# A change to a kernel

A Trainium2 kernel in Tile. Each change is traced through the code before it is run; then its result is given, and at the end why.

## The inputs

From the reference program:

~~~python
D_MODEL = 1024
BATCH = 1
SEQ = 1024
DEPTH = 1
D_MIX = D_MODEL
HEAD_DIM = 64
D_ATTN = D_MIX // 2
N_HEADS = D_ATTN // HEAD_DIM
D_CONV = D_MIX - D_ATTN
D_IN = 3 * D_ATTN + 2 * D_CONV
CONV_WIDTH = 31
DILATED_BRANCHES = ((128, 1), (512, 4), (2048, 16))
ATTN_BLOCK = 128
N_GROUPS = 4
EXPERTS_PER_GROUP = 8
N_EXPERTS = N_GROUPS * EXPERTS_PER_GROUP
TOP_K_INNER = 2
D_EXPERT = D_MODEL // 2
MOE_BLOCK = 256
NORM_EPS = 1e-6
N_MOD = 6
kernel_name = "hybrid_dilated_attn_conformer_hmoe"
_drawn_inputs = setup_inputs
def setup_inputs(seed: int = 0) -> dict:
    key = jax.random.key(seed)
    ks = jax.random.split(key, 24)
    f32 = jnp.float32
    nrm = lambda k, shape, s: jax.random.normal(k, shape, f32) * s
    L = DEPTH
    return {
        "x": nrm(ks[0], (BATCH, SEQ, D_MODEL), 1.0),
        "c": nrm(ks[1], (BATCH, D_MODEL), 1.0),
        "w_mod": nrm(ks[2], (L, D_MODEL, N_MOD * D_MODEL), 0.5 * D_MODEL ** -0.5),
        "b_mod": nrm(ks[3], (L, N_MOD * D_MODEL), 0.01),
        "g_norm1": 1.0 + nrm(ks[4], (L, D_MODEL), 0.02),
        "w_in": nrm(ks[5], (L, D_MODEL, D_IN), D_MODEL ** -0.5),
        "conv_w": nrm(ks[6], (L, CONV_WIDTH, D_CONV), CONV_WIDTH ** -0.5),
        "conv_b": nrm(ks[7], (L, D_CONV), 0.01),
        "conv_ln_g": 1.0 + nrm(ks[8], (L, D_CONV), 0.02),
        "conv_ln_b": nrm(ks[9], (L, D_CONV), 0.01),
        "w_out": nrm(ks[10], (L, D_MIX, D_MODEL), D_MIX ** -0.5),
        "g_norm2": 1.0 + nrm(ks[11], (L, D_MODEL), 0.02),
        "w_router_group": nrm(ks[12], (L, D_MODEL, N_GROUPS), D_MODEL ** -0.5),
        "b_router_group": nrm(ks[13], (L, N_GROUPS), 0.01),
        "w_router_expert": nrm(ks[14], (L, D_MODEL, N_EXPERTS), D_MODEL ** -0.5),
        "b_router_expert": nrm(ks[15], (L, N_EXPERTS), 0.01),
        "w_exp_gate": nrm(ks[16], (L, N_EXPERTS, D_MODEL, D_EXPERT), D_MODEL ** -0.5),
        "w_exp_up": nrm(ks[17], (L, N_EXPERTS, D_MODEL, D_EXPERT), D_MODEL ** -0.5),
        "w_exp_down": nrm(ks[18], (L, N_EXPERTS, D_EXPERT, D_MODEL), D_EXPERT ** -0.5),
        "g_final": 1.0 + nrm(ks[19], (D_MODEL,), 0.02),
    }
def setup_inputs(seed=0):
    import zlib
    import numpy as np
    out = dict(_drawn_inputs(seed))
    spreads = {}
    factors = {'b_mod': 4.584,
     'g_norm1': 8.0,
     'conv_b': 8.0,
     'conv_ln_g': 8.0,
     'conv_ln_b': 8.0,
     'g_norm2': 5.574,
     'b_router_group': 8.0,
     'b_router_expert': 8.0,
     'g_final': 2.834}
    for name, (base, spread) in spreads.items():
        noise = np.random.default_rng([zlib.crc32(name.encode()), seed]).standard_normal(out[name].shape)
        drawn = base * np.exp(spread * noise) if base else spread * noise
        out[name] = __import__('jax').numpy.asarray(drawn.astype(out[name].dtype))
    for name, factor in factors.items():
        out[name] = (out[name] * factor).astype(out[name].dtype)
    return out
~~~

## The kernel

This version passes the check below. Parts that the changes do not touch are left out, as marked.

~~~python
import math
from contextlib import ExitStack
import numpy as np
import concourse.bass as bass
import concourse.tile as tile
from concourse import mybir
from concourse._compat import with_exitstack
F32 = mybir.dt.float32
F32R = mybir.dt.float32r
I32 = mybir.dt.int32
AF = mybir.ActivationFunctionType
OP = mybir.AluOpType
AX = mybir.AxisListType
PSUM = bass.MemoryType.PSUM
DRAM = bass.MemoryType.DRAM
T = 1024
D = 1024
H = 8
E = 32
F = 512
CW = 31
P = 128
EPS = 1e-6
NEG = 1e30
HUGE = 3.4e38
BIG = 8192.0
NOV = 16
NS = 4
MR0 = 3
LO = 8
XP = 18
NEARLY = 3
C0, C1 = 2, 3
LAG = 1
QC = 512
KD = (6, 6, 6, 5)
GC = 256
GUP = None
DP = None
@with_exitstack
def trunk_kernel(ctx, tc, x, c, w_mod, b_mod, g_norm1, w_in, conv_w, conv_b, conv_ln_g, conv_ln_b,
# ... lines 42 to 45 left out
    out = out[0]
    w_mod = w_mod[0]
    w_in = w_in[0]
    conv_w = conv_w[0]
    w_out = w_out[0]
    w_gate, w_up, w_down = w_gate[0], w_up[0], w_down[0]
    consts = ctx.enter_context(tc.tile_pool(name="consts", bufs=1))
    raw = ctx.enter_context(tc.tile_pool(name="raw", bufs=2))
    dram = ctx.enter_context(tc.tile_pool(name="dram", bufs=1, space=DRAM))
    h2d = dram.tile([T, D], F32, name="h2d")
    ybuf = dram.tile([2 * T, D], F32, name="ybuf")
    x1d = dram.tile([T, D], F32, name="x1d")
    modd = dram.tile([4, D], F32, name="modd")
    def load(src):
        t = raw.tile([P, 8, 512], F32, name="raw")
        nc.sync.dma_start(t, src)
        return t
    ident = consts.tile([P, P], F32, name="ident")
    nc.sync.dma_start(ident, cst[:, 0:P])
    ones = consts.tile([P, P], F32, name="ones")
    nc.vector.memset(ones, 1.0)
    mhalf = consts.tile([P, 8], F32, name="mhalf")
    nc.vector.memset(mhalf, -0.5)
    sel = consts.tile([P, 7], F32, name="sel")
    nc.vector.memset(sel, 0.0)
    nc.vector.memset(sel[:, 3:4], 1.0)
    epsc = consts.tile([P, 1], F32, name="epsc")
    nc.vector.memset(epsc, EPS)
    cT = consts.tile([P, 8], F32, name="cT")
    nc.sync.dma_start(cT, c[0].rearrange("(p k) -> p k", k=8))
    ca = consts.tile([P, 8], F32, name="ca")
    nc.scalar.activation(ca, cT, AF.Silu)
    bm = consts.tile([P, 2, 8], F32, name="bm")
    nc.scalar.dma_start(bm, b_mod[0, 0:2 * D].rearrange("(c p k) -> p c k", c=2, k=8))
    g1 = consts.tile([P, 8], F32, name="g1")
    nc.sync.dma_start(g1, g_norm1[0].rearrange("(p k) -> p k", k=8))
    a1 = consts.tile([P, 8], F32, name="a1")
    s1 = consts.tile([P, 8], F32, name="s1")
    def rstd_of(pool, ss, n, scale):
        r = pool.tile([P, n], F32, name="rstd")
        nc.gpsimd.tensor_scalar(r, ss, scale, EPS, op0=OP.mult, op1=OP.add)
        nc.gpsimd.tensor_tensor(r, r, mhalf[:, :n], op=OP.pow)
        return r
    def gp(out, a, b, op):
        nc.gpsimd.tensor_tensor(out, a, b, op=op)
    def split(hi, lo, src, he=None):
        if he is None:
            nc.scalar.copy(hi, src)
        else:
            he.tensor_copy(hi, src)
        nc.vector.tensor_sub(lo, src, hi.bitcast(F32))
    hTp = tc.alloc_tile_pool(name="hTp", bufs=1, side="right")
    hT = [hTp.tile([P, 8, T], F32R, name=f"hT{i}") for i in range(2)]
    wp = tc.alloc_tile_pool(name="wp", bufs=2, side="right")
    xp = tc.alloc_tile_pool(name="xp", bufs=4, side="right")
    ps1 = tc.alloc_tile_pool(name="ps1", bufs=5, space=PSUM)
    psT = tc.alloc_tile_pool(name="psT", bufs=3, space=PSUM)
    def pbank(pool, name="pb", shape=(P, 512)):
        return pool.tile(list(shape), F32, name=name)
    nmod = [0]
    def mod_acc(chunk, half):
        c0 = chunk * D + half * 512
        w = (xp if nmod[0] % 2 else raw).tile([P, 8, 512], F32, name="raw", bufs=2)
        kd = KD[nmod[0]]
        nmod[0] += 1
        nc.sync.dma_start(w, w_mod[:, c0:c0 + 512].rearrange("(p k) f -> p k f", k=8))
        acc = xp.tile([P, 512], F32, name="macc", bufs=2)
        nc.vector.tensor_scalar(acc, w[:, 0, :], ca[:, 0:1], None, op0=OP.mult)
        for k in range(1, kd):
            nc.vector.scalar_tensor_tensor(acc, w[:, k, :], ca[:, k:k + 1], acc, op0=OP.mult, op1=OP.add)
        return w, acc, kd
    macc, mw = {}, {}
    def mod_late(i):
        if i >= 16:
            return
        chunk, c0 = (2, 4, 3, 5)[i // 4], (i % 4) * 256
        w = modp.tile([P, 8, 256], F32, name="wm")
        nc.gpsimd.dma_start(w, w_mod[:, chunk * D + c0:chunk * D + c0 + 256].rearrange("(p k) f -> p k f", k=8))
        mw[i] = w
    def mod_sum(i):
        w = mw[i]
        acc = modp.tile([P, 256], F32, name="macc", bufs=5)
        gp(w, w, ca[:, :, None].to_broadcast([P, 8, 256]), OP.mult)
        for n in (4, 2):
            gp(w[:, 0:n, :], w[:, 0:n, :], w[:, n:2 * n, :], OP.add)
        gp(acc, w[:, 0, :], w[:, 1, :], OP.add)
        macc[i] = acc
    def mod_row(g):
        row = modp.tile([P, 256], F32, name="macc", bufs=5)[0:4, :]
        chunk = (2, 4, 3, 5)[g]
        nc.sync.dma_start(row, b_mod[0, chunk * D:chunk * D + D].rearrange("(a b) -> a b", b=256))
        pm = pbank(psV)
        for i in range(4):
            nc.tensor.matmul(pm[0:4, 0:256], sel[:, 3 - i:7 - i], macc[4 * g + i], start=(i == 0), stop=(i == 3))
        nc.vector.tensor_add(row, pm[0:4, 0:256], row)
        nc.sync.dma_start(modd[g].rearrange("(a b) -> a b", b=256), row)
    xn = {}
    def xload(tt):
        xt = xp.tile([P, D], F32, name="xt", bufs=4)
        nc.sync.dma_start(xt, x[tt * P:(tt + 1) * P, :])
        return xt
    def xnorm(tt, xt):
        ss = xp.tile([P, 1], F32, name="ss")
        t = xp.tile([P, D], F32, name="xn")
        nc.scalar.activation(t, xt, AF.Square, accum_out=ss)
        r = rstd_of(xp, ss, 1, 1.0 / D)
        nc.vector.tensor_scalar(t, xt, r, None, op0=OP.mult)
        xn[tt] = t
    for tt in range(4):
        xnorm(tt, xload(tt))
    for chunk, dst in ((1, a1), (0, s1)):
        pm = pbank(psT)
        for half in range(2):
            w, acc, kd = mod_acc(chunk, half)
            terms = [(w[:, kk, :], ca[:, kk:kk + 1]) for kk in range(kd, 8)] + [(acc, ones[:, 0:1])]
            for i, (m, col) in enumerate(terms):
                for k in range(8):
                    nc.tensor.matmul(pm[64 * half:64 * half + 64, k:k + 1], m[:, k:512:8], col,
                                     start=(i + k == 0), stop=(i == len(terms) - 1), skip_group_check=True)
        if chunk == 1:
            nc.vector.scalar_tensor_tensor(a1, pm[:, 0:8], 1.0, bm[:, 1, :], op0=OP.add, op1=OP.add)
            nc.vector.tensor_mul(a1, a1, g1)
        else:
            nc.vector.tensor_add(s1, pm[:, 0:8], bm[:, 0, :])
    def wcols(c0):
        return load(w_in[:, c0:c0 + 512].rearrange("(p k) f -> p k f", k=8))
    def h_half(half):
        for k in range(8):
            pt = pbank(psT)
            for i in range(4):
                nc.tensor.transpose(pt[:, i * P:(i + 1) * P], xn[half * 4 + i][:, k:D:8], ident)
            sl = slice(half * 512, half * 512 + 512)
            nc.scalar.activation(hT[0][:, k, sl], pt, AF.Identity, scale=a1[:, k:k + 1], bias=s1[:, k:k + 1])
            hf = xp.tile([P, 512], F32, name="hf", tag="macc", bufs=2)
            nc.vector.tensor_scalar(hf, pt, a1[:, k:k + 1], s1[:, k:k + 1], op0=OP.mult, op1=OP.add)
            if k % 2:
                gp(hT[1][:, k, sl], hf, hT[0][:, k, sl].bitcast(F32), OP.subtract)
            else:
                nc.vector.tensor_sub(hT[1][:, k, sl], hf, hT[0][:, k, sl].bitcast(F32))
    h_half(0)
    wgb, wga = [raw.tile([P, 8, 512], F32, name="raw") for i in range(2)]
    def gload(a, b):
        for t, c in ((wgb, 2048), (wga, 1536)):
            nc.sync.dma_start(t[:, :, a:b], w_in[:, c + a:c + b].rearrange("(p k) f -> p k f", k=8))
    gload(0, GC)
    for tt in range(4, 8):
# ... lines 192 to 194 left out
    crow = xp.tile([34, 512], F32, name="crow", bufs=1)
    nc.gpsimd.dma_start(crow[0:CW, :], conv_w)
    nc.gpsimd.dma_start(crow[CW:CW + 1, :], conv_b)
    nc.gpsimd.dma_start(crow[CW + 1:CW + 2, :], conv_ln_g)
    nc.gpsimd.dma_start(crow[CW + 2:CW + 3, :], conv_ln_b)
    pc = pbank(psT)
    for ct in range(4):
        nc.tensor.transpose(pc[:, ct * 34:ct * 34 + 34], crow[:, ct * P:(ct + 1) * P], ident[0:34, 0:34])
    xp.release()
    mhp = tc.alloc_tile_pool(name="mhp", bufs=1, side="left")
    convp = tc.alloc_tile_pool(name="convp", bufs=5, side="left")
    cwT = convp.tile([P, 4, 34], F32, name="cwT", bufs=1)
    nc.scalar.copy(cwT, pc[:, 0:136].rearrange("p (c j) -> p c j", j=34))
    psT.release()
    psV = tc.alloc_tile_pool(name="psV", bufs=3, space=PSUM)
    qkvp = tc.alloc_tile_pool(name="qkvp", bufs=1, side="left", reuse_waits="tile")
    def qk_tile(slot, name, dt=F32):
        return (mhp if slot in (2, 3) else qkvp if slot < 8 else qkp2).tile([P, T], dt, name=name, tag=f"qk{slot}")
    qT = [qk_tile(2 * j, f"q{j}") for j in range(4)]
    kT = [qk_tile(2 * j + 1, f"k{j}") for j in range(4)]
    vt = qkvp.tile([P, 8, 512], F32, name="vt")
    modp = tc.alloc_tile_pool(name="modp", bufs=2, side="right")
    def wsplit(w, j):
        hi = wp.tile([P, 8, P], F32R, name="whi")
        lo = wp.tile([P, 8, P], F32R, name="wlo")
        with tc.high_priority():
            split(hi, lo, w[:, :, j * P:(j + 1) * P])
        return hi, lo
    def projT(*cols):
        parts = [wsplit(*c) for c in cols]
        ps = [[pbank(ps1), pbank(ps1)] for c in cols]
        for half in range(2):
            sl = slice(half * 512, half * 512 + 512)
            for (hi, lo), p in zip(parts, ps):
                for k in range(8):
                    nc.tensor.matmul(p[half], hi[:, k, :], hT[0][:, k, sl], start=(k == 0), stop=False)
                    nc.tensor.matmul(p[half], hi[:, k, :], hT[1][:, k, sl], start=False, stop=False)
                    nc.tensor.matmul(p[half], lo[:, k, :], hT[0][:, k, sl], start=False, stop=(k == 7))
        return ps
    uext = {}
    def gate(ct, pg):
        u = uext[ct] = convp.tile([P, CW - 1 + T], F32, name="cv")
        nc.gpsimd.memset(u[:, 0:CW - 1], 0.0)
        for half in range(2):
            o = CW - 1 + half * 512
            nc.scalar.activation(u[:, o:o + 512], pg[half], AF.Sigmoid)
    def glu(ct, pa):
        for half in range(2):
            o = CW - 1 + half * 512
            nc.vector.tensor_mul(uext[ct][:, o:o + 512], pa[half], uext[ct][:, o:o + 512])
    def mod_next(i):
        mod_late(i + 1)
        mod_sum(i)
# ... lines 248 to 253 left out
    for ct in range(1, 4):
        gate(ct, projT((wgb, ct))[0])
        mod_next(2 * ct)
        if ct == MR0:
            mod_row(0)
        glu(ct, projT((wga, ct))[0])
        mod_next(2 * ct + 1)
    yc = {}
    def conv(ct, j0=0, j1=CW):
        if j0 == 0:
            y = convp.tile([P, CW - 1 + T], F32, name="cv")
            yc[ct] = y[:, 0:T]
        y = yc[ct]
        u = uext[ct]
        for j in range(j0, j1):
            w = cwT[:, ct, j:j + 1]
            if j == 0:
                nc.vector.tensor_scalar(y, u[:, 0:T], w, cwT[:, ct, CW:CW + 1], op0=OP.mult, op1=OP.add)
            else:
                nc.vector.scalar_tensor_tensor(y, u[:, j:j + T], w, y, op0=OP.mult, op1=OP.add)
    wq = wcols(0)
    for j in range(4):
        mod_late(9 + j)
        mod_sum(8 + j)
        ps = projT((wq, j))[0]
        if j == 2:
            mod_row(1)
        for half in range(2):
            nc.scalar.mul(qT[j][:, half * 512:half * 512 + 512], ps[half], 0.125)
    def vsplit(k):
        tags = ("vhi", "vlo") if k % 3 == 0 else ("whi", "wlo")
        hi, lo = [wp.tile([P, 512], F32R, name=n, tag=t, bufs=1 if k % 3 == 0 else 2) for n, t in zip(("vhi", "vlo"), tags)]
        with tc.high_priority():
            split(hi, lo, wv[:, k, :])
        return hi, lo
    wk = wcols(512)
    for j in range(4):
# ... lines 291 to 293 left out
        mod_late(13 + j)
        mod_sum(12 + j)
        ps = projT((wk, j))[0]
        if j == 2:
            mod_row(2)
        for half in range(2):
            nc.scalar.copy(kT[j][:, half * 512:half * 512 + 512], ps[half])
    al01 = raw.tile([P, 8, 512], F32, name="raw")
    for h in range(4):
        nc.sync.dma_start(al01[:, 2 * h:2 * h + 2, :].rearrange("p a f -> p (a f)"), alibi[h])
    pv = [pbank(ps1 if tt < 5 else psV) for tt in range(8)]
    for k in range(8):
        vhi, vlo = v0 if k == 0 else vsplit(k)
# ... lines 307 to 310 left out
            nc.tensor.matmul(pv[tt], hT[1][:, k, ts], vhi, start=False, stop=(k == 7))
    for tt in range(8):
        nc.scalar.copy(vt[:, tt, :], pv[tt])
    mod_row(3)
    psV.release()
    ps1.release()
    modp.release()
    wp.release()
    hTp.release()
    mixp = tc.alloc_tile_pool(name="mixp", bufs=2, side="right", reuse_waits="tile")
    mix = [mixp.tile([P, 8, 512], F32, name="raw") for i in range(2)]
    qkp2 = tc.alloc_tile_pool(name="qkp2", bufs=1, side="left", reuse_waits="tile")
    att0 = tc.alloc_tile_pool(name="att0", bufs=1, side="right", reuse_waits="tile")
    att = tc.alloc_tile_pool(name="att", bufs=2, side="right", reuse_waits="tile")
    psc = tc.alloc_tile_pool(name="psc", bufs=5, space=PSUM, reuse_waits="tile")
    psm = tc.alloc_tile_pool(name="psm", bufs=2, space=PSUM, reuse_waits="tile")
    pso = tc.alloc_tile_pool(name="pso", bufs=1, space=PSUM, reuse_waits="tile")
    SLOTS = ((8, 10), (12, 0), (2, 8), (4, 10))
    als = [[al01[:, 4 * i + 2 * a:4 * i + 2 * a + 2, :].rearrange("p a f -> p (a f)") for a in range(2)] for i in (0, 1, 0, 1)]
    cur = []
    def qk_parts(hp):
        parts = []
        for i, nm in enumerate("qk"):
            parts.append([qk_tile(SLOTS[hp][j] + i, f"{nm}{'hl'[j]}{hp}", F32R) for j in range(2)])
        cols = (0, QC, T) if hp == 0 else (0, T)
        for c0, c1 in zip(cols, cols[1:]):
            for (hi, lo), src in zip(parts, (qT, kT)):
                split(hi[:, c0:c1], lo[:, c0:c1], src[hp][:, c0:c1])
        if hp in (1, 2):
            for a in range(2):
                nc.sync.dma_start(als[hp + 1][a], alibi[2 * hp + 2 + a])
        return parts
    def scores(hp, qq, ql, parts):
# ... lines 344 to 346 left out
        L = (qb + 1) * P
        cuts = [0, L] if L <= 512 else [0, L // 2, L]
        qs = slice(qb * P, (qb + 1) * P)
        ns = [att.tile([P, T], F32, name="ns", bufs=NS) for a in range(2)]
        st = [att.tile([P, 4], F32, name="st", bufs=4) for a in range(2)]
        for i, (c0, c1) in enumerate(zip(cuts, cuts[1:])):
            sc = [psc.tile([P, 512], F32, name="sc")[:, 0:c1 - c0] for a in range(2)]
            for n, (q_, k_) in enumerate(((qh, kh), (qh, klo), (qlo, kh))):
                for a in range(2):
                    pa = slice(64 * a, 64 * a + 64)
                    nc.tensor.matmul(sc[a], q_[pa, qs], k_[pa, c0:c1], start=(n == 0), stop=(n == 2))
            for a in range(2):
                nc.vector.tensor_tensor_reduce(ns[a][:, c0:c1], sc[a], al[a][:, T - L + c0:T - L + c1], -1.0,
                                               st[a][:, 3:4] if i else NEG, OP.add, OP.min,
                                               st[a][:, 0:1] if i == len(cuts) - 2 else st[a][:, 3:4])
        for a in range(2):
            nc.scalar.activation(ns[a][:, :L], ns[a][:, :L], AF.Exp, bias=st[a][:, 0:1], scale=-1.0,
# ... lines 364 to 366 left out
    def flip(hp, qq, ql, a, ns, st):
        qb = 2 * qq + ql
        if ql == a == 0:
            pT = (att if qq % 2 else att0).tile([P, 2, 8, 256], F32, name=f"pT{qq % 2}", bufs=1)
            cur[:] = pT, pso.tile([P, 512], F32, name="po")
        pT, po = cur
        for s0 in range(0, qb + 1, 4):
            s1_ = min(qb + 1, s0 + 4)
            pt = psm.tile([P, 4, P], F32, name="pt")
            for sb in range(s0, s1_):
                nc.tensor.transpose(pt[:, sb - s0, :], ns[:, sb * P:(sb + 1) * P], ident)
            if a and hp > 2:
                nc.vector.tensor_copy(pT[:, a, s0:s1_, ql * P:(ql + 1) * P], pt[:, 0:s1_ - s0, :])
            else:
                nc.scalar.copy(pT[:, a, s0:s1_, ql * P:(ql + 1) * P], pt[:, 0:s1_ - s0, :])
        nc.tensor.matmul(po[64 * a:64 * a + 64, 256 + ql * P:256 + ql * P + P], st[:, 2:3].to_broadcast([P, 64]), ident,
                         start=True, stop=True, skip_group_check=True)
    def values(hp, qq):
        nsb = 2 * qq + 2
        pT, po = cur
        for sb in range(nsb):
            q0 = P if sb == nsb - 1 else 0
            for a in range(2):
                nc.tensor.matmul(po[64 * a:64 * a + 64, q0:256],
                                 vt[:, sb, (2 * hp + a) * 64:(2 * hp + a) * 64 + 64],
                                 pT[:, a, sb, q0:256], start=(sb == 0), stop=(sb >= nsb - 2),
                                 skip_group_check=True)
        m = mix[qq // 2][:, hp, qq % 2 * 256:qq % 2 * 256 + 256]
        nc.scalar.copy(m, po[:, 256:512])
        nc.vector.tensor_tensor(m, po[:, 0:256], m, op=OP.mult)
    def add_up(parts, t):
        gp(t[:, 0, :], parts[0], parts[1], OP.add)
        gp(t[:, 2, :], parts[2], parts[3], OP.add)
        gp(t[:, 0, :], t[:, 0, :], t[:, 2, :], OP.add)
    def total(t):
        p = psm.tile([P, 512], F32, name="pt")
        nc.tensor.matmul(p, ones, t[:, 0, :], start=True, stop=True)
        return p
    lnh = att.tile([P, 4, 2], F32, name="lnh", bufs=1)
    nc.gpsimd.tensor_scalar(lnh, cwT[:, :, CW + 1:CW + 3], 0.5, 1.0, op0=OP.mult, op1=OP.mult)
    def conv_tail(half):
        sl = slice(half * 512, half * 512 + 512)
# ... lines 409 to 411 left out
        yield
        pm = total(sq)
        for ct in range(4):
            nc.vector.scalar_tensor_tensor(y[ct], pm, -1.0 / 512, y[ct], op0=OP.mult, op1=OP.add)
        for ct in range(4):
            nc.scalar.activation(sq[:, ct, :], y[ct], AF.Square)
        add_up([sq[:, ct, :] for ct in range(4)], sq)
        yield
        pv = psm.tile([P, 512], F32, name="pt")
        for t in range(4):
            nc.tensor.matmul(pv[:, t:t + 1], sq[:, 0, t * P:(t + 1) * P], ones[:, 0:1], start=True, stop=True)
        var = att.tile([P, 4], F32, name="var")
        nc.scalar.copy(var, pv[:, 0:4])
        r = rstd_of(att, var, 4, 1.0 / 512)
        yield
        pr = psm.tile([P, 512], F32, name="pt")
        for t in range(4):
            nc.tensor.matmul(pr[:, t * P:(t + 1) * P], r[:, t:t + 1].to_broadcast([P, P]), ident, start=True, stop=True)
        for ct in range(4):
            nc.vector.tensor_mul(y[ct], pr, y[ct])
            gb = [lnh[:, ct, i:i + 1] for i in range(2)]
            nc.scalar.activation(sq[:, ct, :], y[ct], AF.Tanh, scale=gb[0], bias=gb[1])
            nc.gpsimd.tensor_scalar(y[ct], y[ct], *gb, op0=OP.mult, op1=OP.add)
            nc.vector.scalar_tensor_tensor(sq[:, ct, :], sq[:, ct, :], 1.0, y[ct], op0=OP.add, op1=OP.mult)
        yield
    def wo_load(half, gt1b):
        w = raw.tile([P, 8, 512], F32, name="raw").rearrange("p (k a) f -> p k (a f)", a=2)
        nc.sync.dma_start(w, w_out[half * 512:half * 512 + 512, :].rearrange("(k p) f -> p k f", p=P))
        for k in range(4):
            gp(w[:, k, :], w[:, k, :], gt1b, OP.mult)
        return w
    def bcast(dst, row):
        nc.sync.dma_start(dst, row.to_broadcast([P, D]))
    wraw, gt1b = {}, []
    def load_gt1():
        g = convp.tile([P, CW - 1 + T], F32, name="cv")[:, 0:D]
        bcast(g, modd[0:1, :])
        return g
    def scale_wo(half):
        wraw[half] = wo_load(half, gt1b[0])
    for ct in range(4):
# ... lines 453 to 457 left out
    ahead = []
    for n in range(len(units) + LAG):
        if n < len(units):
            u = units[n]
            if u[1:] == (0, 0):
                parts = qk_parts(u[0])
            ahead.append((u, scores(*u, parts)))
        if n >= LAG:
            u, (ns, st_) = ahead.pop(0)
            for a in range(2):
                flip(*u, a, ns[a], st_[a])
# ... lines 469 to 477 left out
    wop = tc.alloc_tile_pool(name="wop", bufs=1, side="right", reuse_waits="tile")
    korder = (4, 5, 6, 7, 2, 3, 0, 1)
    wo = {}
    for k in (4, 2, 6, 0):
        if k == 0:
            wop0 = tc.alloc_tile_pool(name="wop0", bufs=1, side="right", reuse_waits="tile")
        t = (att0 if k == 4 else wop if k else wop0).tile([P, 2, 2, T], F32R, name=f"wo{k}", tag="pT0" if k == 4 else f"wo{k}")
        for j in range(2):
            wo[k + j] = [t[:, j, i, :] for i in range(2)]
    rawl = tc.alloc_tile_pool(name="rawl", bufs=1, side="left", reuse_waits="tile")
    rtc = tc.alloc_tile_pool(name="rtc", bufs=1, side="left", reuse_waits="tile")
    bc = tc.alloc_tile_pool(name="bc", bufs=1, side="left", reuse_waits="tile")
    a2b = bc.tile([P, D], F32, name="a2b")
    sh2b = bc.tile([P, D], F32, name="sh2b")
    NR = 8
    nload = [0]
    rings = {}
    def ring(i):
        i %= NR
        if i not in rings:
            if i < 5:
                rings[i] = (raw if i < 2 else rawl if i == 2 else mixp).tile([P, 8, 512], F32, name="raw")
            else:
                rings[i] = (wop if i > 5 else att0).tile([P, 8, 512], F32, name="raw", tag=("pT0", "wo6", "wo2")[i - 5])
        return rings[i]
    def eload(src, eng=nc.sync, slot=None):
        t = ring(nload[0] if slot is None else slot)
        nload[0] += slot is None
        if src.shape[1] == 4:
            t_ = t.rearrange("p (k a) f -> p k (a f)", a=2)
        else:
            t_ = t
        h = src.shape[1] // 2
        for i in range(2):
            eng.dma_start(t_[:, i * h:i * h + h], src[:, i * h:i * h + h])
        return t
    def wsrc(e, i, dyn=None):
        w = (w_gate, w_up, w_down)[i]
        w = w[e] if dyn is None else w[bass.ds(dyn, 1)].rearrange("o a b -> (o a) b")
        return w.rearrange("(p k) f -> p k f", k=4 if i == 2 else 8)
    wk3 = tc.alloc_tile_pool(name="wk3", bufs=2, side="left", reuse_waits="tile")
    psr = tc.alloc_tile_pool(name="psr", bufs=1, space=PSUM, reuse_waits="tile")
    v = nc.vector
    def mix_parts(tt):
        parts = {}
        if tt > 1:
            t = [wk3.tile([P, 8, P], F32R, name=n) for n in ("mh", "ml")]
        def half(k0):
            if tt > 1:
                p = [u[:, k0:k0 + 4, :] for u in t]
            elif k0:
                u = qk_tile(2 + tt, "mc", F32R).rearrange("p (i k a) -> p i k a", i=2, k=4)
                p = [u[:, i] for i in range(2)]
            else:
                p = [wk3.tile([P, 8, P], F32R, name=n)[:, 0:4, :] for n in ("mh", "ml")]
            split(*p, mix[tt // 4][:, k0:k0 + 4, tt % 4 * P:tt % 4 * P + P])
            for k in range(4):
                parts[k0 + k] = [q[:, k, :] for q in p]
        return parts, [lambda: half(4), lambda: half(0)]
    def po_tiles():
        return [psc.tile([P, 512], F32, name="sc") for i in range(2)]
    def x_load(tt):
        xt = wk3.tile([P, D], F32, name="xr")
        nc.sync.dma_start(xt, x[tt * P:(tt + 1) * P, :])
        return xt
    xr = {0: x_load(0), 1: x_load(1)}
    bcast(a2b, modd[1:2, :])
    bcast(sh2b, modd[2:3, :])
    g2b = wk3.tile([P, D], F32, name="h2")
    bcast(g2b, g_norm2[0:1, :])
    v.scalar_tensor_tensor(a2b, a2b, 1.0, g2b, op0=OP.add, op1=OP.mult)
    cs = rtc.tile([P, 2 * P + 48], F32, name="cs")
    nc.sync.dma_start(cs, cst[:, P:])
    tri = cs[:, 0:P]
    iota = cs[:, P:2 * P]
# ... lines 553 to 555 left out
    wr = wk3.tile([P, 8, 36], F32, name="wr", bufs=1)
    wr2 = wk3.tile([P, 8, 36], F32, name="wr2", bufs=1)
    br = wk3.tile([1, 36], F32, name="br", bufs=1)
    col = wk3.tile([P, 3, 8], F32, name="col", bufs=1)
    nc.sync.dma_start(wr[:, :, 0:4], w_rg[0].rearrange("(p k) g -> p k g", k=8))
    nc.sync.dma_start(wr[:, :, 4:36], w_re[0].rearrange("(p k) g -> p k g", k=8))
    nc.sync.dma_start(br[:, 0:4], b_rg)
    nc.sync.dma_start(br[:, 4:36], b_re)
    for i, src in enumerate((modd[1], modd[2], g_norm2[0])):
        nc.sync.dma_start(col[:, i, :], src.rearrange("(p k) -> p k", k=8))
    nc.gpsimd.tensor_scalar(col[:, 0, :], col[:, 0, :], 1.0, 1.0, op0=OP.add, op1=OP.mult)
    gp(col[:, 0, :], col[:, 0, :], col[:, 2, :], OP.mult)
    gp(wr2, wr, col[:, 0, :, None].to_broadcast([P, 8, 36]), OP.mult)
    crow = wk3.tile([P, 36], F32, name="crow", bufs=1)
    def shift_logits():
        pl = psm.tile([P, 512], F32, name="pt")
        for k in range(8):
            nc.tensor.matmul(pl[:, 0:36], col[:, 1, k:k + 1].to_broadcast([P, P]), wr[:, k, :], start=(k == 0), stop=False)
        nc.tensor.matmul(pl[:, 0:36], ones[0:1, :], br, start=False, stop=True)
        nc.scalar.copy(crow, pl[:, 0:36])
    OH = rtc.tile([P, 16, E], F32, name="OH")
    S = rtc.tile([P, 16, 4], F32R, name="S")
    Sf = S.bitcast(F32)
    rk = rtc.tile([P, 16], F32, name="rk")
    sv = wk3.tile([P, 16], F32, name="sv", bufs=1)
    Cc = rtc.tile([P, E], F32, name="Cc")
    zer = wk3.tile([P, E], F32, name="zer", bufs=1)
    nc.gpsimd.memset(zer, 0.0)
    nc.gpsimd.memset(Cc, 0.0)
    for k in range(2):
        nc.gpsimd.tensor_copy(Sf[:, 8 * k:8 * k + 8, 0], tok1)
        nc.gpsimd.memset(Sf[:, 8 * k:8 * k + 8, 1], float(k))
    ptab = psr.tile([P, 4, 2, E], F32, name="ptab")
    def first_min(ng, m, n):
        t = wk3.tile([P, n], F32, name=f"t{n}")
        mi = wk3.tile([P, 1], F32, name="mi")
        v.tensor_scalar(t, ng, m, -100.0, op0=OP.is_equal, op1=OP.mult)
        v.tensor_tensor_reduce(t, t, iota[:, 0:n], 1.0, HUGE, OP.add, OP.min, mi)
        return t, mi
    def onehots(i):
        o = wk3.tile([P, P], F32R, name="ohr")
        v.tensor_scalar(o, iota, sv[:, i:i + 1], None, op0=OP.is_equal)
        return o
    def route(tt, lg):
        sm = wk3.tile([P, 12], F32, name="sm")
        gm, gs, m1, m2, ex, den = [sm[:, i:i + 1] for i in range(6)]
        wt = sm[:, 6:8]
        ng = wk3.tile([P, 4], F32, name="ng")
        v.tensor_tensor_reduce(ng, lg[:, 0:4], zer[:, 0:4], -1.0, HUGE, OP.add, OP.min, gm)
        t, mi = first_min(ng, gm, 4)
        pen = wk3.tile([P, 4], F32, name="pen")
        v.tensor_scalar(pen, t, mi, -NEG, op0=OP.not_equal, op1=OP.mult)
        nc.scalar.activation(ng, ng, AF.Exp, bias=gm, scale=-1.0, accum_out=gs)
        el = wk3.tile([P, E], F32, name="el")
        v.tensor_tensor_reduce(el.rearrange("p (g e) -> p g e", g=4), lg[:, 4:36].rearrange("p (g e) -> p g e", g=4),
                               pen[:, :, None].to_broadcast([P, 4, 8]), -1.0, HUGE, OP.add, OP.min, m1)
        t, mi = first_min(el, m1, E)
        ohk = [OH[:, 8 * k + tt, :] for k in range(2)]
        big = wk3.tile([P, E], F32, name="big")
# ... lines 615 to 626 left out
        A = wk3.tile([P, E], F32, name="A")
        v.tensor_add(A, ohk[0], ohk[1])
        pr = psm.tile([P, 512], F32, name="pt")
        nc.tensor.matmul(pr[:, 0:E], ones, Cc, start=True, stop=False)
        nc.tensor.matmul(pr[:, 0:E], tri, A, start=False, stop=True)
        v.tensor_add(Cc, Cc, A)
        t = wk3.tile([P, 2, E], F32, name="rkt")
# ... lines 634 to 638 left out
        s0 = wk3.tile([P, 2, 4, 2], F32, name="s0")
        for q in range(2):
            v.scalar_tensor_tensor(s0[:, :, :, q], rk[:, ks, None].to_broadcast([P, 2, 4]), float(P), Sf[:, ks, :],
                                   op0=OP.is_ge if q else OP.is_lt, op1=OP.mult)
        RH = wk3.tile([P, 2, 8, E], F32R, name="RH", bufs=1)
        v.tensor_tensor(RH, OH[:, ks, None, :].to_broadcast([P, 2, 8, E]),
                        s0.rearrange("p k a q -> p k (a q)")[:, :, :, None].to_broadcast([P, 2, 8, E]), op=OP.mult)
        for k in range(2):
            nc.tensor.matmul(ptab, onehots(8 * k + tt), RH[:, k, :, :], start=(tt == 0 and k == 0),
                             stop=(tt == 7 and k == 1), skip_group_check=True)
    def products(po, parts, ks):
        for k in ks:
            for half in range(2):
                sl = slice(half * 512, half * 512 + 512)
                lh, ll = parts[k]
                nc.tensor.matmul(po[half], lh, wo[k][0][:, sl], start=(k == korder[0]), stop=False)
                nc.tensor.matmul(po[half], lh, wo[k][1][:, sl], start=False, stop=False)
                nc.tensor.matmul(po[half], ll, wo[k][0][:, sl], start=False, stop=(k == korder[-1]))
    def second_norm(tt, po):
        ts = slice(tt * P, (tt + 1) * P)
        xt = xr.pop(tt)
        for half in range(2):
            sl = slice(half * 512, half * 512 + 512)
            v.tensor_add(xt[:, sl], po[half], xt[:, sl])
        ss = wk3.tile([P, 1], F32, name="ss")
        h2 = wk3.tile([P, D], F32, name="h2")
        nc.scalar.activation(h2, xt, AF.Square, accum_out=ss)
        r = rstd_of(wk3, ss, 1, 1.0 / D)
        xT = mhp.tile([P, 8, P], F32, name="xT", tag=f"qk{2 + tt % 2}")
        for kk in range(2):
            pt = psm.tile([P, 4, P], F32, name="pt")
            for k in range(4):
                nc.tensor.transpose(pt[:, k, :], xt[:, 4 * kk + k:D:8], ident)
            nc.scalar.copy(xT[:, 4 * kk:4 * kk + 4, :], pt)
        if tt == 7:
            gp(h2, xt, a2b, OP.mult)
            nc.scalar.mul(h2, h2, r)
            gp(h2, h2, sh2b, OP.add)
        else:
            v.scalar_tensor_tensor(h2, xt, r, a2b, op0=OP.mult, op1=OP.mult)
            v.tensor_add(h2, h2, sh2b)
        nc.sync.dma_start(h2d[ts, :], h2)
        nc.sync.dma_start(x1d[ts, :], xt)
        if tt + 2 < 8:
            xr[tt + 2] = x_load(tt + 2)
        def logits():
            pl = psm.tile([P, 512], F32, name="pt")
            for k in range(8):
                nc.tensor.matmul(pl[:, 0:36], xT[:, k, :], wr2[:, k, :], start=(k == 0), stop=(k == 7))
            lg = wk3.tile([P, 36], F32, name="lg")
            v.scalar_tensor_tensor(lg, pl[:, 0:36], r, crow, op0=OP.mult, op1=OP.add)
            return lg
        return logits
    p0 = [mix_parts(0), mix_parts(1)]
    po = [po_tiles() for tt in range(2)]
    for i, k in enumerate(korder):
        if i % 4 == 0:
            p0[0][1][i // 4]()
# ... lines 697 to 723 left out
    early_t, late_t = [[rtc.tile([P, n], dt, name=f"{nm}{n}") for nm, dt in (("ti", I32), ("si", I32), ("ws", F32))]
                       for n in (LO, E - LO + NOV)]
    tb = rtc.tile([P, 4, 2, E], F32, name="tb")
    def slots(e):
        return [t[:, e:e + 1] for t in early_t] if e < LO else [t[:, e - LO:e - LO + 1] for t in late_t]
    def tables(tb, dst, pool):
        ti, si, ws = dst
        n = tb.shape[-1]
        em = pool.tile([P, n], F32, name=f"em{n}", bufs=1)
        v.tensor_scalar(em, tb[:, 0, :], 0.0, BIG, op0=OP.is_equal, op1=OP.mult)
        v.scalar_tensor_tensor(ti, tb[:, 0, :], -1.0, em, op0=OP.add, op1=OP.add)
        v.scalar_tensor_tensor(em, tb[:, 0, :], -1.0, em, op0=OP.add, op1=OP.add)
        v.scalar_tensor_tensor(si, em, 2.0, tb[:, 1, :], op0=OP.mult, op1=OP.add)
        v.tensor_add(ws, tb[:, 2, :], tb[:, 3, :])
    t0 = wk3.tile([P, 4, LO], F32, name="t0", bufs=1)
# ... lines 739 to 746 left out
    tabp = tc.alloc_tile_pool(name="tabp", bufs=1, side="right", reuse_waits="tile")
    gt2b = tabp.tile([P, D], F32, name="gt2b")
    pos = tabp.tile([1, E + 1], I32, name="pos")
    ovr = tabp.tile([1, NOV], I32, name="ovr")
    moe = tc.alloc_tile_pool(name="moe", bufs=2, side="right", reuse_waits="tile")
    psx = tc.alloc_tile_pool(name="psx", bufs=1, space=PSUM)
    psg = tc.alloc_tile_pool(name="psg", bufs=2, space=PSUM)
    NX = 3
    xe = [mhp.tile([P, D], F32, name=f"xe{i}", tag=f"qk{2 + i}") if i < 2 else moe.tile([P, D], F32, name=f"xe{i}", bufs=1)
          for i in range(NX)]
    for t in xe:
        nc.gpsimd.memset(t, 0.0)
    scat = []
    gat = []
    def gather(e):
        t = xe[len(gat) % NX]
        i = nc.gpsimd.indirect_dma_start(
            out=t, out_offset=None, in_=h2d[:, :],
            in_offset=bass.IndirectOffsetOnAxis(ap=slots(e)[0], axis=0),
            bounds_check=T - 1, oob_is_err=False)
        gat.append(i)
        return t
    def wparts(w, pool=None):
        for i in range(4):
            hi = moe.tile([P, 2, 512], F32R, name="ehi", bufs=3)
            lo = moe.tile([P, 2, 512], F32R, name="elo", bufs=3)
            src = w[:, 2 * i:2 * i + 2, :]
            nc.scalar.copy(hi, src)
            (nc.gpsimd if i == pool else nc.vector).tensor_tensor(lo, src, hi.bitcast(F32), op=OP.subtract)
            yield i, hi, lo
    st = {}
    def stage_w(e, dyn=None):
        w = st.setdefault(("w", e), [])
        while len(w) < 3:
            w.append(eload(wsrc(e, len(w), dyn), slot=2 + len(w) if e > E else None))
    def stage_x(e):
        xt = st.pop(("g", e))
        xh = moe.tile([P, 8, P], F32R, name="xh")
        xl = moe.tile([P, 8, P], F32R, name="xl")
        for kk in range(2):
            pt = psx.tile([P, 4, P], F32, name="pt")
            for k in range(4):
                nc.tensor.transpose(pt[:, k, :], xt[:, 4 * kk + k:D:8], ident)
            split(xh[:, 4 * kk:4 * kk + 4, :], xl[:, 4 * kk:4 * kk + 4, :], pt)
        st["x", e] = xh, xl
    def stage_gu(*es):
        xs = [st.pop(("x", e)) for e in es]
        ps = []
        for w, nm in zip(st["w", es[0]], ("pg", "pu")):
            p = [psg.tile([P, F], F32, name=nm) for e in es]
            for i, hi, lo in wparts(w, GUP):
                for o, (xh, xl) in zip(p, xs):
                    for kk in range(2):
                        k = 2 * i + kk
                        nc.tensor.matmul(o, xh[:, k, :], hi[:, kk, :], start=(k == 0), stop=False)
                        nc.tensor.matmul(o, xh[:, k, :], lo[:, kk, :], start=False, stop=False)
                        nc.tensor.matmul(o, xl[:, k, :], hi[:, kk, :], start=False, stop=(k == 7))
            ps.append(p)
        for e, pg, pu in zip(es, *ps):
            hs = moe.tile([P, F], F32, name="hs")
# ... lines 807 to 809 left out
    def stage_h(e):
        hs = st.pop(("h", e))
        pt = psx.tile([P, 4, P], F32, name="pth")
        for k in range(4):
            nc.tensor.transpose(pt[:, k, :], hs[:, k:F:4], ident)
        if e == E:
            hh, hl = [moe.tile([P, 8, P], F32R, name=nm)[:, 0:4, :] for nm in ("xh", "xl")]
        else:
            hh, hl = [moe.tile([P, 4, P], F32R, name=nm, bufs=1) for nm in ("hh", "hl")]
        split(hh, hl, pt)
        st["t", e] = hh, hl
    def stage_d(*es):
        hs = [st.pop(("t", e)) for e in es]
        wd = st.pop(("w", es[0]))[2]
        py = psx.tile([P, D], F32, name="py")
        py = [[py[:, 0:512], py[:, 512:1024]]]
        if len(es) > 1:
            py.append([psg.tile([P, F], F32, name=nm) for nm in ("pg", "pu")])
        for k, hi, lo in wparts(wd, DP):
            for (hh, hl), o2 in zip(hs, py):
                for half, o in enumerate(o2):
                    nc.tensor.matmul(o, hh[:, k, :], hi[:, half, :], start=(k == 0), stop=False)
                    nc.tensor.matmul(o, hh[:, k, :], lo[:, half, :], start=False, stop=False)
                    nc.tensor.matmul(o, hl[:, k, :], hi[:, half, :], start=False, stop=(k == 3))
        for e, o2 in zip(es, py):
            _, si, ws = slots(e)
            ys = moe.tile([P, D], F32, name="ys")
            for half, o in enumerate(o2):
                sl = slice(half * 512, half * 512 + 512)
                nc.vector.scalar_tensor_tensor(ys[:, sl], o, ws, gt2b[:, sl], op0=OP.mult, op1=OP.mult)
            s = nc.gpsimd.indirect_dma_start(
                out=ybuf[:, :], out_offset=bass.IndirectOffsetOnAxis(ap=si, axis=0),
                in_=ys, in_offset=None, bounds_check=2 * T - 1, oob_is_err=False)
            for o in scat:
                tc.declare_no_dep(s.ins, o.ins, reason="each slot has its own row")
            scat.append(s)
    def stage_g(e):
        st["g", e] = gather(e)
    order = [e for e in range(E) for e in ((e, E) if e == XP else (e,))]
    def next_x():
        n = nx[0]
        nx[0] += 1
        stage_x(order[n])
        if n + NX < len(order):
            stage_g(order[n + NX])
    nx = [0]
    def pth(p, n):
        return psx.tile([P, 512], F32, name="pth")[0:p, 0:n]
    class Scratch:
        def __init__(self):
            self.t = moe.tile([P, D], F32, name="ys")
            self.n = 0
        def __call__(self, p, n):
            o = self.n
            self.n += n
            return self.t[0:p, o:o + n]
# ... lines 866 to 916 left out
    def overflow_tables():
# ... lines 918 to 945 left out
        RH = moe.tile([P, 16, 4, NOV], F32R, name="RHo", tag="ys")
        v.tensor_tensor(RH, oh[:, :, None, :].to_broadcast([P, 16, 4, NOV]),
                        Sf[:, :, :, None].to_broadcast([P, 16, 4, NOV]), op=OP.mult)
        for i in range(16):
            o = moe.tile([P, F], F32R, name="ohr", tag="hs")[:, 0:P]
# ... lines 951 to 960 left out
    both = lambda e: (e, E) if e == XP else (e,)
# ... lines 962 to 983 left out
    def overflow(j):
        with tc.If(nov > j, preferred_fallthrough_block=False):
            if j == 1:
                overflow_tables()
            eid = nc.values_load(ovr[0:1, j:j + 1], engines=[mybir.EngineType.SP], min_val=0, max_val=E - 1)
            e = E + j
            stage_w(e, eid)
            for f in (stage_g, stage_x, stage_gu, stage_h, stage_d):
                f(e)
            if j + 1 < NOV:
                overflow(j + 1)
# ... lines 995 to 998 left out
    for tt in range(8):
# ... lines 1000 to 1007 left out
        fs = moe.tile([P, 2], F32, name="fst")
# ... lines 1009 to 1035 left out
_INS = ["x", "c", "w_mod", "b_mod", "g_norm1", "w_in", "conv_w", "conv_b", "conv_ln_g", "conv_ln_b", "w_out",
        "g_norm2", "w_router_group", "b_router_group", "w_router_expert", "b_router_expert",
        "w_exp_gate", "w_exp_up", "w_exp_down", "g_final"]
_OUTS = [((1, 1024, 1024), "float32")]
def kernel(**inputs):
# ... lines 1041 to 1046 left out
    for name in _INS + ["alibi", "cst"]:
        a = np.ascontiguousarray(given[name])
        arrays[f"in_{name}_dram"] = a
        args.append(nc.dram_tensor(f"in_{name}_dram", a.shape, mybir.dt.from_np(a.dtype), kind="ExternalInput").ap())
    for i, (shape, dtype) in enumerate(_OUTS):
        dt = mybir.dt.from_np(np.dtype(dtype))
        args.append(nc.dram_tensor(f"out_{i}_dram", shape, dt, kind="ExternalOutput").ap())
# ... lines 1054 to 1059 left out
~~~

## The check

Each version is built for the chip and then run in the instruction-level simulator with its race detector on. The run must end, and the outputs must be finite and agree with the reference within bounds. A version can fail by a data race, a semaphore race, a deadlock, NaN or inf, wrong values, a read of memory that it has not written, or a refusal by the build. The simulator fills memory that was never written with NaN and refuses most reads of bytes that still belong to an earlier tile. Tile gives a tile its slot at its first write; tiles of one tag take their slots in the order in which the code first writes them, while other ready work may be reordered; a deadlock over slots is found when the kernel is built. The race detector takes semaphore waits and drains, with what follows from them, as order. Queue order serves between TensorE's matmuls and transposes, except in the row-tile case below; on another engine it does not order a compute instruction's write after an earlier compute instruction's read, whatever the distance. It also counts as data races, when nothing orders them, two engines on one PSUM bank and 32-partition quadrant, reads included; two matmuls from different row tiles of one tiling mode into one bank and quadrant; and two Pool instructions in which different Q7 cores both read or both write the same 16 partitions, the cores being counted from each operand's start partition. A wait on an engine's compute instruction covers its earlier compute instructions. Most reads of SBUF or PSUM bytes last written under another tensor's name are refused, padding included.

## Change 1, to the kernel above

~~~diff
--- before.py
+++ after.py
@@ -26,14 +26,12 @@
 BIG = 8192.0
 NOV = 16
 NS = 4
-MR0 = 3
 LO = 8
 XP = 18
 NEARLY = 3
 C0, C1 = 2, 3
 LAG = 1
 QC = 512
-KD = (6, 6, 6, 5)
 GC = 256
 GUP = None
 DP = None
@@ -66,9 +64,6 @@
     nc.vector.memset(ones, 1.0)
     mhalf = consts.tile([P, 8], F32, name="mhalf")
     nc.vector.memset(mhalf, -0.5)
-    sel = consts.tile([P, 7], F32, name="sel")
-    nc.vector.memset(sel, 0.0)
-    nc.vector.memset(sel[:, 3:4], 1.0)
     epsc = consts.tile([P, 1], F32, name="epsc")
     nc.vector.memset(epsc, EPS)
     cT = consts.tile([P, 8], F32, name="cT")
@@ -102,43 +97,37 @@
     psT = tc.alloc_tile_pool(name="psT", bufs=3, space=PSUM)
     def pbank(pool, name="pb", shape=(P, 512)):
         return pool.tile(list(shape), F32, name=name)
-    nmod = [0]
-    def mod_acc(chunk, half):
-        c0 = chunk * D + half * 512
-        w = (xp if nmod[0] % 2 else raw).tile([P, 8, 512], F32, name="raw", bufs=2)
-        kd = KD[nmod[0]]
-        nmod[0] += 1
-        nc.sync.dma_start(w, w_mod[:, c0:c0 + 512].rearrange("(p k) f -> p k f", k=8))
-        acc = xp.tile([P, 512], F32, name="macc", bufs=2)
-        nc.vector.tensor_scalar(acc, w[:, 0, :], ca[:, 0:1], None, op0=OP.mult)
-        for k in range(1, kd):
-            nc.vector.scalar_tensor_tensor(acc, w[:, k, :], ca[:, k:k + 1], acc, op0=OP.mult, op1=OP.add)
-        return w, acc, kd
-    macc, mw = {}, {}
+    def mod_load(eng, pool, g, k, bufs):
+        w = pool.tile([P, 4, 512], F32, name="wm", bufs=bufs)
+        c0 = g * 2 * D
+        eng.dma_start(w, w_mod[:, c0:c0 + 2 * D].rearrange("(p k) (j f) -> p k j f", k=8, f=512)[:, k])
+        return w
+    def mod_mm(pm, w, k):
+        for j in range(4):
+            nc.tensor.matmul(pm[32 * j:32 * j + 32, :], ca[:, k:k + 1].to_broadcast([P, 32]), w[:, j, :],
+                             start=(k == 0), stop=(k == 7), skip_group_check=True)
+    mw, mps, mbias = {}, {}, {}
     def mod_late(i):
         if i >= 16:
             return
-        chunk, c0 = (2, 4, 3, 5)[i // 4], (i % 4) * 256
-        w = modp.tile([P, 8, 256], F32, name="wm")
-        nc.gpsimd.dma_start(w, w_mod[:, chunk * D + c0:chunk * D + c0 + 256].rearrange("(p k) f -> p k f", k=8))
-        mw[i] = w
+        g, k = 1 + i // 8, i % 8
+        mw[i] = mod_load(nc.gpsimd, modp, g, k, 2)
+        if k == 4:
+            b = mbias[g] = modp.tile([P, 512], F32, name="mb", bufs=2)
+            for j in range(4):
+                c0 = g * 2 * D + j * 512
+                nc.gpsimd.dma_start(b[32 * j:32 * j + 32, :], b_mod[0:1, c0:c0 + 512].to_broadcast([32, 512]))
     def mod_sum(i):
-        w = mw[i]
-        acc = modp.tile([P, 256], F32, name="macc", bufs=5)
-        gp(w, w, ca[:, :, None].to_broadcast([P, 8, 256]), OP.mult)
-        for n in (4, 2):
-            gp(w[:, 0:n, :], w[:, 0:n, :], w[:, n:2 * n, :], OP.add)
-        gp(acc, w[:, 0, :], w[:, 1, :], OP.add)
-        macc[i] = acc
+        g, k = 1 + i // 8, i % 8
+        if k == 0:
+            mps[g] = pbank(psV)
+        mod_mm(mps[g], mw.pop(i), k)
     def mod_row(g):
-        row = modp.tile([P, 256], F32, name="macc", bufs=5)[0:4, :]
-        chunk = (2, 4, 3, 5)[g]
-        nc.sync.dma_start(row, b_mod[0, chunk * D:chunk * D + D].rearrange("(a b) -> a b", b=256))
-        pm = pbank(psV)
-        for i in range(4):
-            nc.tensor.matmul(pm[0:4, 0:256], sel[:, 3 - i:7 - i], macc[4 * g + i], start=(i == 0), stop=(i == 3))
-        nc.vector.tensor_add(row, pm[0:4, 0:256], row)
-        nc.sync.dma_start(modd[g].rearrange("(a b) -> a b", b=256), row)
+        b = mbias[g]
+        nc.vector.tensor_add(b, mps[g], b)
+        for j in range(4):
+            r = (0, 2) if g == 1 else (1, 3)
+            nc.sync.dma_start(modd[r[j // 2]:r[j // 2] + 1, j % 2 * 512:j % 2 * 512 + 512], b[32 * j:32 * j + 1, :])
     xn = {}
     def xload(tt):
         xt = xp.tile([P, D], F32, name="xt", bufs=4)
@@ -153,20 +142,20 @@
         xn[tt] = t
     for tt in range(4):
         xnorm(tt, xload(tt))
-    for chunk, dst in ((1, a1), (0, s1)):
-        pm = pbank(psT)
-        for half in range(2):
-            w, acc, kd = mod_acc(chunk, half)
-            terms = [(w[:, kk, :], ca[:, kk:kk + 1]) for kk in range(kd, 8)] + [(acc, ones[:, 0:1])]
-            for i, (m, col) in enumerate(terms):
-                for k in range(8):
-                    nc.tensor.matmul(pm[64 * half:64 * half + 64, k:k + 1], m[:, k:512:8], col,
-                                     start=(i + k == 0), stop=(i == len(terms) - 1), skip_group_check=True)
-        if chunk == 1:
-            nc.vector.scalar_tensor_tensor(a1, pm[:, 0:8], 1.0, bm[:, 1, :], op0=OP.add, op1=OP.add)
-            nc.vector.tensor_mul(a1, a1, g1)
-        else:
-            nc.vector.tensor_add(s1, pm[:, 0:8], bm[:, 0, :])
+    pm = pbank(psT)
+    for k in range(8):
+        mod_mm(pm, mod_load(nc.sync, xp, 0, k, 4), k)
+    mrow = xp.tile([P, 512], F32, name="mrow", bufs=1)
+    nc.scalar.copy(mrow, pm)
+    pc0 = pbank(psT)
+    for j in range(4):
+        c0 = 8 * (j // 2)
+        for k in range(8):
+            nc.tensor.matmul(pc0[64 * (j % 2):64 * (j % 2) + 64, c0 + k:c0 + k + 1], mrow[32 * j:32 * j + 1, k:512:8],
+                             ones[32 * j:32 * j + 1, 0:1], start=True, stop=True, skip_group_check=True)
+    nc.vector.tensor_add(s1, pc0[:, 0:8], bm[:, 0, :])
+    nc.vector.scalar_tensor_tensor(a1, pc0[:, 8:16], 1.0, bm[:, 1, :], op0=OP.add, op1=OP.add)
+    nc.vector.tensor_mul(a1, a1, g1)
     def wcols(c0):
         return load(w_in[:, c0:c0 + 512].rearrange("(p k) f -> p k f", k=8))
     def h_half(half):
@@ -176,7 +165,7 @@
                 nc.tensor.transpose(pt[:, i * P:(i + 1) * P], xn[half * 4 + i][:, k:D:8], ident)
             sl = slice(half * 512, half * 512 + 512)
             nc.scalar.activation(hT[0][:, k, sl], pt, AF.Identity, scale=a1[:, k:k + 1], bias=s1[:, k:k + 1])
-            hf = xp.tile([P, 512], F32, name="hf", tag="macc", bufs=2)
+            hf = xp.tile([P, 512], F32, name="hf", bufs=2)
             nc.vector.tensor_scalar(hf, pt, a1[:, k:k + 1], s1[:, k:k + 1], op0=OP.mult, op1=OP.add)
             if k % 2:
                 gp(hT[1][:, k, sl], hf, hT[0][:, k, sl].bitcast(F32), OP.subtract)
@@ -254,8 +243,6 @@
     for ct in range(1, 4):
         gate(ct, projT((wgb, ct))[0])
         mod_next(2 * ct)
-        if ct == MR0:
-            mod_row(0)
         glu(ct, projT((wga, ct))[0])
         mod_next(2 * ct + 1)
     yc = {}
@@ -276,7 +263,7 @@
         mod_late(9 + j)
         mod_sum(8 + j)
         ps = projT((wq, j))[0]
-        if j == 2:
+        if j == 0:
             mod_row(1)
         for half in range(2):
             nc.scalar.mul(qT[j][:, half * 512:half * 512 + 512], ps[half], 0.125)
@@ -294,10 +281,9 @@
         mod_late(13 + j)
         mod_sum(12 + j)
         ps = projT((wk, j))[0]
-        if j == 2:
-            mod_row(2)
         for half in range(2):
             nc.scalar.copy(kT[j][:, half * 512:half * 512 + 512], ps[half])
+    mod_row(2)
     al01 = raw.tile([P, 8, 512], F32, name="raw")
     for h in range(4):
         nc.sync.dma_start(al01[:, 2 * h:2 * h + 2, :].rearrange("p a f -> p (a f)"), alibi[h])
@@ -311,7 +297,6 @@
             nc.tensor.matmul(pv[tt], hT[1][:, k, ts], vhi, start=False, stop=(k == 7))
     for tt in range(8):
         nc.scalar.copy(vt[:, tt, :], pv[tt])
-    mod_row(3)
     psV.release()
     ps1.release()
     modp.release()
~~~

### Trace

1. The hunks, in order.
- Constants `MR0`, `KD` and the tile `sel` are removed.
- `mod_acc` gives way to `mod_load` (tag `wm`, [P,4,512], 8 KiB a partition) and `mod_mm` (four 32-partition outputs in one PSUM bank).
- `mod_late` loads group g = 1 + i//8, slice k = i%8, and at k == 4 a bias tile `mb` (bufs=2, in `modp`).
- `mod_sum` accumulates into `mps[g]` from `psV`; `mod_row` adds the bias and writes `modd`.
- The early block uses `pm`, `mrow` and `pc0` (two `psT` tiles) and writes `s1`, `a1`.
- `hf` gets its own tag in `xp`.
- `mod_row(1)` moves to j == 0 of the wq loop, `mod_row(2)` to after the wk loop; `mod_row(0)` and `mod_row(3)` go.

2. `mod_load`. Columns g·2048 to g·2048+2048, rows split `(p k)`, slice `[:, k]` has shape [128,4,512]. Row 8p+k meets `ca[p,k]`, the layout of `cT` (`"(p k) -> p k", k=8`). Each partition reads 2048 contiguous floats. For g = 2 the last column is 6143, inside 6·1024.

3. `mod_mm`. The stationary operand is `ca[:, k]` broadcast to [128,32]; the moving one is `w[:, j, :]`, 512 wide. The output `pm[32j:32j+32, :]` is 512 fp32, one bank, quadrant j. Does `start=(k == 0)` for j = 1 clear the bits of j = 0? The Trainium skill, "PSUM — Partial Sum Buffer", states that the zero region is the bank on the quadrants written only, and that different column tiles may use one bank at once. Each j owns its quadrant, so trips k = 1..7 add correctly. All four matmuls start at SBUF partition 0, one row tile. Output starts are 0, 32, 64, 96, all multiples of 32.

4. Contents of `pm` for g = 0: quadrant 0 = shift columns 0..511, quadrant 1 = shift 512..1023, quadrants 2 and 3 = the scale halves. All 128 partitions and 512 columns are written, so `nc.scalar.copy(mrow, pm)` reads no unwritten byte.

5. The `pc0` loop, by hand. Operands `mrow[32j:32j+1, k:512:8]` (K = 1, M = 64) and `ones[32j:32j+1, 0:1]`.
- j = 0: operands at partition 0, output partitions 0..63, columns 0..7.
- j = 1: operands at partition 32, output 64..127, columns 0..7.
- j = 2: operands at partition 64, output 0..63, columns 8..15.
- j = 3: operands at partition 96, output 64..127, columns 8..15.
Values: output partition m of j = 0 is `mrow[0, 8m+k]`, feature 8m+k; for j = 1 partition 64+m is feature 512+8m+k = 8(64+m)+k. That matches `bm` and `g1`. `s1` takes columns 0..7 (chunk 0), `a1` columns 8..15 (chunk 1), as before. `start=True` on each clears bits only, and nothing accumulates, so the data stays.

6. Do those matmuls collide in the bank? The Trainium skill, "TensorE: Matmul & The Clock Gate", states that the row of the tile position comes from the start partition of the operands, and that matmuls in distinct row groups run concurrently. So j = 0..3 are row tiles 0, 32, 64, 96, all with the same K = 1, M = 64 shape, hence one tiling mode. `pc0 = pbank(psT)` is a single tile, one bank. j = 0 and j = 2 both write quadrants 0 and 1; j = 1 and j = 3 both write quadrants 2 and 3. Neighbours j = 0 and j = 1 are on disjoint quadrants and are clean. Is j = 2 ordered after j = 0? Between them stand eight j = 1 matmuls and nothing else. All 32 matmuls read `mrow` and `ones`, and their waits are met before j = 0, k = 0: the single copy into `mrow`, the memset of `ones`. No printed line puts another engine's access to `pc0` between them; the VectorE reads follow the whole loop. Tile gives two TensorE instructions on one bank queue order only, and the check does not accept queue order across row tiles. Disjoint columns (0..7 against 8..15) do not help, since the rule is per bank and quadrant. The matmul j = 2, k = 0 therefore conflicts with the j = 0 writes, on every schedule.

7. Legality of the same matmuls. Operand starts are 0/32/64/96, both operands of a matmul start together, output starts are 0 or 64, dtype fp32 with a stride-8 stationary of 64 columns. These fit the positions named in step 6; the printed lines show no refusal.

8. Late groups. Lines 248 to 253 are left out; they hold the ct = 0 calls, which must cover i = 0, 1. The printed calls run `mod_sum` 2..7 in the ct loop, 8..11 in the wq loop, 12..15 in the wk loop, each after its `mod_late`. `mbias[1]` is made at `mod_late(4)`, `mbias[2]` at `mod_late(12)` (wq, j = 3). `mod_row(1)` at wq j = 0 follows `mod_sum(7)`, the stop of group 1; `mod_row(2)` follows `mod_sum(15)`. Both read finished sums.

9. Slots. `wm` in `modp` has two slots: load i+1 waits for the matmuls of i−1, which come earlier in the code. `psV` has three slots: `mps[1]`, `mps[2]`, then `pv[5..7]`. `pv[6]` reuses the slot of `mps[1]`, freed by `mod_row(1)`; `pv[7]` needs `mps[2]`, freed by `mod_row(2)`, written before the `pv` loop. No cycle forms. `psT` holds `pm`, `pc0`, then the `pt` tiles, which rotate after the copy and the `s1`/`a1` reads.

10. `mod_row` mapping. g = 1 holds chunks 2 and 3, `r = (0, 2)`; g = 2 holds chunks 4 and 5, `r = (1, 3)`. The old order `(2, 4, 3, 5)` put chunk 2 in row 0, 4 in row 1, 3 in row 2, 5 in row 3, the same. The bias DMAs fill all four quadrants of `b` from columns g·2048 + 512j before `tensor_add`, which has one PSUM input and one SBUF input.

11. Space. In `xp`, `raw` (2 × 16 KiB) becomes `wm` (4 × 8 KiB), `macc` (2 × 2 KiB) becomes `hf` (2 × 2 KiB), and `mrow` adds 2 KiB. In `modp`, `macc` 5 KiB becomes `mb` 4 KiB. At the `xp` phase: consts about 1.3, raw 32, hT 64, wp 20 (whi, wlo 16, vhi, vlo 4), xp 32 + 16 + 16 + 4 + 2 + 2 = 72, about 190 KiB, under the roughly 208 KiB usable.

12. Weighing. Values, slots and space close. The one fault is step 6: row tiles 0 and 64, and 32 and 96, write the same bank and quadrants of `pc0` with no semaphore between. It is met early, before `h_half(0)`. A build refusal of the tile positions is the lesser possibility and no printed line supports it. The forecast is a data race, a PSUM bank conflict.

Verdict before the run: it fails with a data race (chance of passing: 8 in 100).

### Result

The version failed with a data race.

~~~text
PsumBankConflict: PSUM bank conflict (core 0): PE WRITE(pb_189) and the earlier PE WRITE(pb_189) both use PSUM bank 7, partitions 0-31, and nothing orders them: the earlier instruction is PE instruction #40 and engine PE is only synchronized with PE instructions through #32. PSUM collision: two Tensor Engine matmuls from different row tiles (stationary operands at SBUF partitions 0 and 64, tiling mode 32x64) write the same PSUM bank quadrant (partitions 0-63 and 0-63) without ordering. The PE array runs different row tiles of one tiling mode concurrently; on trn2 this is NRT error 1004 (PSUM_COLLISION) at 4 or more fp32 columns per matmul and silently wrong sums at 1-2 columns.
Prior Instruction I-197 :  PE Matmult out=[dt.float32@pb_189_set+7:[[512, 64], [1, 1]]] in=[dt.float32@ones_69_set:[[128, 1], [1, 1]], dt.float32@mrow_187_set+7:[[512, 1], [8, 64]]] start_tensor_calc=True stop_tensor_calc=True tile_size=(32, 64) tile_position=(0, 0) 
Current Instruction I-206 :  PE Matmult out=[dt.float32@pb_189_set+8:[[512, 64], [1, 1]]] in=[dt.float32@ones_69_set+8192:[[128, 1], [1, 1]], dt.float32@mrow_187_set+32768:[[512, 1], [8, 64]]] start_tensor_calc=True stop_tensor_calc=True tile_size=(32, 64) tile_position=(64, 0) 
~~~

## Trying a fix

Step 6 found this: I-197 is j = 0, k = 7 at `tile_position=(0, 0)`, I-206 is j = 2, k = 0 at (64, 0), both on partitions 0-63 of `pb_189`. Contracting all 128 partitions against `ident` column 32j leaves one row tile; j = 3 against j = 1 is cured alike.

~~~diff
--- before.py
+++ after.py
@@ -152,6 +152,6 @@
         c0 = 8 * (j // 2)
         for k in range(8):
-            nc.tensor.matmul(pc0[64 * (j % 2):64 * (j % 2) + 64, c0 + k:c0 + k + 1], mrow[32 * j:32 * j + 1, k:512:8],
-                             ones[32 * j:32 * j + 1, 0:1], start=True, stop=True, skip_group_check=True)
+            nc.tensor.matmul(pc0[64 * (j % 2):64 * (j % 2) + 64, c0 + k:c0 + k + 1], mrow[:, k:512:8],
+                             ident[:, 32 * j:32 * j + 1], start=True, stop=True, skip_group_check=True)
     nc.vector.tensor_add(s1, pc0[:, 0:8], bm[:, 0, :])
     nc.vector.scalar_tensor_tensor(a1, pc0[:, 8:16], 1.0, bm[:, 1, :], op0=OP.add, op1=OP.add)
~~~

All 32 matmuls now start at SBUF partition 0 with K = 128, so queue order serves between them. Column 32j of `ident` picks row 32j of `mrow`; the other 127 terms are zero times finite values, since the copy writes all of `mrow`. The shape, 128 by 64 with stride 8, is that of the removed early matmuls. No tile or bank is added. What remains is a later fault in the `mps` groups that the early stop hid; a pass is likely. Chance of passing: 88 in 100.

The patched version passed the check.

The pass confirms the cure: the 32 matmuls into `pc0` now lie in one row tile, where queue order serves, and their values hold in the simulator; the patched version was not run on a chip. That `ident` holds an identity rests on the contents of `cst`, which are not printed; the passing values bear it out. No order is added. Given up is the chance that different row tiles overlap. A separate PSUM tile for each `j // 2` would be another place to mend, not tried.

## Why change 1 failed

The rule, in the check and in the Trainium skill, "PSUM — Partial Sum Buffer", is that two matmuls from different row tiles of one tiling mode may not write one bank and quadrant without an order between them. Before the change, `m[:, k:512:8]` and its column spanned all 128 partitions, so every matmul there lay in one row tile. On trn2 that page reports silently wrong sums at 1–2 columns; whether matmuls nine apart overlap there is not run.

The trace in hindsight. Step 6 decided it, and its forecast of the pair and of the waits held. The failure at run time settles the legality in step 7, the slots in step 9 and the space in step 11: the build accepted them. Step 8 rested on left-out lines for i = 0, 1; the patched version, with those lines unchanged, passes, which bears out the indexing and values there.

To carry over. When a change slices matmul operands at partitions 32·j, list each matmul's row tile and its output bank and quadrant; writes from two row tiles of one tiling mode into one PSUM bank and quadrant are unordered unless a semaphore wait or a drain, or what follows from one, orders them, even at disjoint columns and several instructions apart.
